# A change to a kernel

A Trainium2 kernel in raw Bass. Each change is traced through the code before it is run; then its result is given, and at the end why.

## The inputs

From the reference program:

~~~python
D_MODEL = 1024
BATCH = 1
SEQ = 1024
DEPTH = 1
CHUNK = 64
Q_BLOCK = 128
EPS = 1e-6
DA_HEADS = 4
DA_HEAD_DIM = 64
DA_V_DIM = 2 * DA_HEAD_DIM
DA_WIDTH = DA_HEADS * DA_V_DIM
ALIBI_MAX = 8.0
RET_HEADS = 4
RET_QK_DIM = 64
RET_V_DIM = 128
RET_WIDTH = RET_HEADS * RET_V_DIM
MIX_WIDTH = DA_WIDTH + RET_WIDTH
DA_Q_COLS = DA_HEADS * 2 * DA_HEAD_DIM
DA_K_COLS = DA_HEADS * 2 * DA_HEAD_DIM
DA_V_COLS = DA_WIDTH
RET_Q_COLS = RET_HEADS * RET_QK_DIM
RET_K_COLS = RET_HEADS * RET_QK_DIM
RET_V_COLS = RET_WIDTH
RET_G_COLS = RET_WIDTH
IN_COLS = DA_Q_COLS + DA_K_COLS + DA_V_COLS + RET_Q_COLS + RET_K_COLS + RET_V_COLS + RET_G_COLS
MOE_GROUPS = 4
MOE_EXPERTS_PER_GROUP = 8
MOE_EXPERTS = MOE_GROUPS * MOE_EXPERTS_PER_GROUP
MOE_TOP_K = 2
MOE_HIDDEN = 512
MOE_BLOCK = 128
N_MIXERS = 4
D_FF = 4 * D_MODEL
RMS_EPS = 1e-6
CONV_KERNEL = 31
SHORT_CONV = 3
FOX_HEADS = 16
FOX_HEAD_DIM = D_MODEL // FOX_HEADS
GLA_HEADS = 4
GLA_DK = D_MODEL // 2
GLA_DV = D_MODEL
def setup_inputs(seed=0):
    out = dict(first_inputs(seed))
    for name, value in second_inputs(seed + 1).items():
        if name != "x":
            out[name + "_2"] = value
    return out
def setup_inputs(seed=0):
    import zlib
    import numpy as np
    out = dict(_drawn_inputs(seed))
    spreads = {}
    factors = {'da_lambda_q2': 8.0,
     'router_group_b': 4.538,
     'router_expert_b': 3.091,
     'a_b_in_2': 4.532,
     'a_ln_b_2': 5.151,
     'a_b_out_2': 3.086}
    for name, (base, spread) in spreads.items():
        noise = np.random.default_rng([zlib.crc32(name.encode()), seed]).standard_normal(out[name].shape)
        drawn = base * np.exp(spread * noise) if base else spread * noise
        out[name] = __import__('jax').numpy.asarray(drawn.astype(out[name].dtype))
    for name, factor in factors.items():
        out[name] = (out[name] * factor).astype(out[name].dtype)
    return out
~~~

## The kernel

This version passes the check below. Parts that the changes do not touch are left out, as marked.

~~~python
import math
from contextlib import ExitStack
import numpy as np
import concourse.bass as bass
from concourse import mybir
F32 = mybir.dt.float32
F16 = mybir.dt.float16
BF16 = mybir.dt.bfloat16
I32 = mybir.dt.int32
ALU = mybir.AluOpType
ACT = mybir.ActivationFunctionType
AX = mybir.AxisListType
P = 128
S = 1024
D = 1024
TT = S // P
KT = D // P
NH = 4
DH = 64
DV = 128
CHUNK = 64
EPS = 1e-6
NE = 32
NG = 4
EG = NE // NG
HID = 512
DFF = 4 * D
TAPS = 31
LAMBDA_INIT = 0.8 - 0.6 * math.exp(-0.3 * 0)
WS = 64.0
IWS = 1.0 / WS
UC = 512
UK = 4
SLOTS = 4
BLK_MAX = NE + 15
NOVER = BLK_MAX - NE
PAD = TAPS - 1
DENSE_A = 16
def constants():
# ... lines 40 to 52 left out
    ar = lambda n: np.tile(np.arange(n, dtype=np.float64), (P, 1))
# ... lines 54 to 66 left out
RET_COLS = NH * P + NH * DH + NH * P + 2 * DV
M_ID, M_IO, M_IOB = 0, P, 2 * P
M_REV = M_IOB + BLK_MAX + 1
M_TOK = M_REV + NE
M_EPS = M_TOK + TT
M_ONE = M_EPS + 1
MISC_COLS = M_ONE + P
class Chain:
    def __init__(self, engine, sem, base=0):
        self.engine, self.sem, self.n, self.base = engine, sem, 0, base
    def done(self, instruction):
        self.n += 1
        instruction.then_inc(self.sem, 1)
        self.engine.wait_ge(self.sem, self.base + self.n)
def build(nc, a, out):
    with ExitStack() as ctx:
        def sb(name, cols, dt=F32, rows=P):
            return ctx.enter_context(nc.sbuf_tensor(name, [rows, cols], dt))
        def sem(name):
            return ctx.enter_context(nc.semaphore(name))
        H = sb("resid", TT * D)[:, :].rearrange("p (t d) -> p t d", t=TT)
        XTF = sb("xt", 2 * KT * S // 2)
        XH = XTF[:, 0:4096].bitcast(F16).rearrange("p (k t) -> p k t", k=KT)
        XL = XTF[:, 4096:8192].bitcast(F16).rearrange("p (k t) -> p k t", k=KT)
        stage = sb("stage", SLOTS * UK * UC)
        split = sb("split", SLOTS * 2 * UK * UC, F16)
        AR = sb("arena", 12288)
# ... lines 94 to 98 left out
        Z = sb("zone", 2304)
# ... lines 100 to 135 left out
        WORK = AR[:, 8192:12288]
# ... lines 137 to 142 left out
        XG = [XTF[:, 1024 * i:1024 * i + 1024] for i in range(2)]
# ... lines 144 to 147 left out
        YG = [[AR[:, 2048 * i + 1024 * k:2048 * i + 1024 * k + 1024] for k in range(2)] for i in range(4)]
        XO, XOT = XTF[:, 4096:5120], XTF[:, 5120:6144]
# ... lines 150 to 154 left out
        U = AR[:, 0:KT * (PAD + S)].rearrange("p (k t) -> p k t", k=KT)
# ... lines 156 to 165 left out
        xn_rows = nc.dram_tensor("xn_rows", (S, D), F32, kind="Internal").ap()
        y_rows = nc.dram_tensor("y_rows", ((BLK_MAX + 1) * P, D), F32, kind="Internal").ap()
        x2_rows = nc.dram_tensor("x2_rows", (TT, P, D), F32, kind="Internal").ap()
        PS = ctx.enter_context(nc.psum_tensor("ps", [P, 4, 512], F32))
        PT = ctx.enter_context(nc.psum_tensor("pt", [P, 4, 512], F32))
        def tpair(par):
            return PT[:, 2 * par:2 * par + 2, :].rearrange("p b (k c) -> p (b k) c", k=4)
        def wstage(s):
            return stage[:, s * 2048:(s + 1) * 2048] if s < SLOTS else AR[:, (s - 4) * 2048:(s - 3) * 2048]
        def whi(s):
            if s < SLOTS:
                return split[:, s * 4096:s * 4096 + 2048]
            return AR[:, 4096 + (s - 4) * 2048:4096 + (s - 4) * 2048 + 1024].bitcast(F16)
        def wlo(s):
            if s < SLOTS:
                return split[:, s * 4096 + 2048:(s + 1) * 4096]
            return AR[:, 4096 + (s - 4) * 2048 + 1024:4096 + (s - 3) * 2048].bitcast(F16)
        QR = AR[:, 0:2048].rearrange("p (t s) -> p t s", t=2)
        KR = AR[:, 2048:4096].rearrange("p (t s) -> p t s", t=2)
        VR = AR[:, 4096:8192].rearrange("p (t v) -> p t v", t=TT)
        SG = AR[:, 8192:12288].rearrange("p (t v) -> p t v", t=TT)
        Qh, Ql, Kh, Kl = [AR[:, 2048 * i:2048 * i + 2048].bitcast(F16).rearrange("p (h s) -> p h s", h=NH)
                          for i in range(4)]
        V = AR[:, 8192:12288].rearrange("p (t v) -> p t v", t=TT)
# ... lines 190 to 206 left out
        s_rsc = sem("ret_scores")
        s_rm = sem("ret_masked")
        s_rst = sem("ret_state")
        s_ro = sem("ret_out")
        s_rss = sem("ret_std")
# ... lines 212 to 293 left out
        def load_unit(eng, n):
            s, r = n % SLOTS, n // SLOTS
            if r:
                eng.wait_ge(s_wh[s], r)
                eng.wait_ge(s_wo[s], r)
            eng.dma_start(wstage(s), a["w_dense_a"][n]).then_inc(s_wl[s], 16)
        def split_hi(act, n):
            s, r = n % SLOTS, n // SLOTS
            act.wait_ge(s_wl[s], 16 * (r + 1))
            if r:
                g = last_group(n - SLOTS)
                act.wait_ge(s_full[g % 4], g // 4 + 1)
            nc.scalar.activation(whi(s), wstage(s), ACT.Copy, scale=WS).then_inc(s_wh[s], 1)
        def split_lo(dve, n):
            s, r = n % SLOTS, n // SLOTS
            dve.wait_ge(s_wh[s], r + 1)
            nc.vector.scalar_tensor_tensor(out=wlo(s), in0=wstage(s), scalar=WS, in1=whi(s),
                                           op0=ALU.mult, op1=ALU.subtract).then_inc(s_wo[s], 1)
        def product(pe, out_ap, lh, ll, rh, rl, start, stop):
            nc.tensor.matmul(out_ap, lh, rh, start=start, stop=False)
            nc.tensor.matmul(out_ap, lh, rl, start=False, stop=False)
            return nc.tensor.matmul(out_ap, ll, rh, start=False, stop=stop)
        def last_group(n):
            return 8 * (n // 2) + 7 if n < 12 else 62 + (n - 12) // 2
# ... lines 318 to 337 left out
        def norm_stats(act, ch, t):
            ch.done(nc.scalar.activation(junk[:, :], H[:, t, :], ACT.Square, accum_out=ss[:, t:t + 1]))
            nc.scalar.activation(std[:, t:t + 1], ss[:, t:t + 1], ACT.Sqrt, bias=eps, scale=1.0 / D)\
                .then_inc(s_std, 1)
        def xn_wait(dve, r, t):
            n = TT * r + t
            if n >= 2:
                dve.wait_ge(s_tr, n - 1)
        def norm_scale(dve, ch, r, t, nstd):
            dve.wait_ge(s_std, nstd)
            ch.done(nc.vector.reciprocal(rstd[:, t:t + 1], std[:, t:t + 1]))
            xn_wait(dve, r, t)
            nc.vector.scalar_tensor_tensor(out=xn[:, t % 2, :], in0=H[:, t, :], scalar=rstd[:, t:t + 1],
                                           in1=gb[:, :], op0=ALU.mult, op1=ALU.mult).then_inc(s_xn, 1)
        def transposes(pe, r, t, src):
            n = TT * r + t
            pe.wait_ge(s_xn, n + 1)
            if n >= 2:
                pe.wait_ge(s_xl, n - 1)
            for k in range(KT):
                i = nc.tensor.transpose(tpair(t % 2)[:, k, :], src(t, k), ident)
            i.then_inc(s_tr, 1)
        def xt_hi(act, r, t):
            act.wait_ge(s_tr, TT * r + t + 1)
            nc.scalar.activation(XH[:, :, t * P:(t + 1) * P], tpair(t % 2), ACT.Copy).then_inc(s_xh, 1)
        def xt_lo(dve, r, t):
            dve.wait_ge(s_xh, TT * r + t + 1)
            nc.vector.tensor_tensor(XL[:, :, t * P:(t + 1) * P], tpair(t % 2), XH[:, :, t * P:(t + 1) * P],
                                    ALU.subtract).then_inc(s_xl, 1)
        FM = [True, False, False, True, True, False]
        def chunk_groups(c):
            if c == 0:
                return [(4 * th + ft, ft, th) for th in range(2) for ft in range(4)]
            if FM[c]:
                return [(8 * c + 2 * ft + th, ft, th) for ft in range(4) for th in range(2)]
            return [(8 * c + t, 0, t) for t in range(TT)]
        def chunk_dest(c, ft, tk):
            tok = slice(tk * 512, tk * 512 + 512)
            return [lambda: (QR if ft < 2 else KR)[:, ft % 2, tok], lambda: VR[:, tk, :], lambda: SG[:, tk, :],
                    lambda: (Qh[:, ft, tok], Ql[:, ft, tok]), lambda: (Kh[:, ft, tok], Kl[:, ft, tok]), lambda: V[:, tk, :]][c]()
        CHUNK_SCALE = [IWS, IWS, IWS, IWS * DH ** -0.5, IWS, IWS]
        BLOCKS = [(h, i) for h in range(NH) for i in range(TT)]
        NB = len(BLOCKS)
        def aT(par):
            return XTF[:, 4096 + par * 1024:4096 + (par + 1) * 1024].rearrange("p (k q) -> p k q", k=KT)
        def PB(par, m):
            return XTF[:, (2 * par + m) * 1024:(2 * par + m + 1) * 1024]
        def SC(m):
            return PS[:, 2 * m:2 * m + 2, :].rearrange("p b c -> p (b c)")
# ... lines 387 to 392 left out
        BASE = [4, 4, 4, 4, 0, 0]
        def expert_load(sp, kind, e):
            s0 = {"up": 0, "gate": 2, "down": 4}[kind]
            for i in range(2):
                s = s0 + i
                if not (isinstance(e, int) and BASE[s] + e == 0):
                    sp.wait_ge(s_wh[s], BASE[s] + e)
                    sp.wait_ge(s_wo[s], BASE[s] + e)
                src = a["w_" + kind][bass.ds(2 * e + i, 1), :, :].rearrange("o p c -> (o p) c")
                sp.dma_start(wstage(s), src).then_inc(s_wl[s], 16)
        def expert_hi(act, s, e):
            act.wait_ge(s_wl[s], 16 * (BASE[s] + 1) + 16 * e)
            if not (isinstance(e, int) and e == 0):
                act.wait_ge([s_u, s_u, s_g, s_g, s_d[0], s_d[1]][s], e)
            nc.scalar.activation(whi(s), wstage(s), ACT.Copy, scale=WS).then_inc(s_wh[s], 1)
        def expert_lo(dve, s, e):
            dve.wait_ge(s_wh[s], BASE[s] + 1 + e)
            nc.vector.scalar_tensor_tensor(out=wlo(s), in0=wstage(s), scalar=WS, in1=whi(s),
                                           op0=ALU.mult, op1=ALU.subtract).then_inc(s_wo[s], 1)
        def expert_lo_pool(pool, e):
            s = 5
            pool.wait_ge(s_wh[s], BASE[s] + 1 + e)
            pool.sem_inc(s_seen, 1)
            nc.gpsimd.tensor_scalar(wstage(s), wstage(s), WS, None, ALU.mult).then_inc(s_sc, 1)
            pool.wait_ge(s_sc, e + 2)
            nc.gpsimd.tensor_tensor(wlo(s), wstage(s), whi(s), ALU.subtract).then_inc(s_wo[s], 1)
        def expert_product(pe, bank, s0, e, lh, ll, done, between=None):
            for i in range(2):
                s = s0 + i
                if i and between:
                    between()
                pe.wait_ge(s_wo[s], BASE[s] + 1 + e)
                for kk in range(UK):
                    k, c = i * UK + kk, slice(kk * UC, kk * UC + UC)
                    m = product(pe, bank, lh[:, k, :], ll[:, k, :], whi(s)[:, c], wlo(s)[:, c], k == 0, k == KT - 1)
            m.then_inc(done, 1)
        def overflow(eng, body):
            eng.wait_ge(s_slots, 1)
            n = eng.value_load(n_over, min_val=0, max_val=NOVER)
            with eng.If(n > 0):
                with eng.Fori(0, NOVER) as j:
                    with eng.If(j < n):
                        body(j)
        RB = BASE[0] + NE
        def load_b(sp, m):
            s, r = m % SLOTS, RB + m // SLOTS
            sp.wait_ge(s_wh[s], r)
            sp.wait_ge(s_wo[s], r)
            sp.dma_start(wstage(s), a["w_dense_b"][m]).then_inc(s_wl[s], 16)
        def last_group_b(m):
            return 77 + 16 * (m // 4) + m % 4 // 2 * 2 if m < 8 else 110 + (m - 8) // 2
        def hi_b(act, m):
            s, r = m % SLOTS, RB + m // SLOTS
            act.wait_ge(s_wl[s], 16 * (r + 1))
            if m >= SLOTS:
                g = last_group_b(m - SLOTS)
                act.wait_ge(s_full[g % 4], g // 4 + 1)
            nc.scalar.activation(whi(s), wstage(s), ACT.Copy, scale=WS).then_inc(s_wh[s], 1)
        def lo_b(dve, m):
            s, r = m % SLOTS, RB + m // SLOTS
            dve.wait_ge(s_wh[s], r + 1)
            nc.vector.scalar_tensor_tensor(out=wlo(s), in0=wstage(s), scalar=WS, in1=whi(s),
                                           op0=ALU.mult, op1=ALU.subtract).then_inc(s_wo[s], 1)
        def group_b(pe, g, units, feature_major, ft, tk):
            pe.wait_ge(s_free[g % 4], g // 4)
            for ui, m in enumerate(units):
                s, r = m % SLOTS, RB + m // SLOTS
                pe.wait_ge(s_wo[s], r + 1)
                for kk in range(UK):
                    k = ui * UK + kk
                    if feature_major:
                        c = slice(kk * UC + ft * P, kk * UC + ft * P + P)
                        t = slice(tk * 512, tk * 512 + 512)
                        i = product(pe, PS[:, g % 4, :], whi(s)[:, c], wlo(s)[:, c], XH[:, k, t], XL[:, k, t],
                                    k == 0, k == KT - 1)
                    else:
                        c = slice(kk * UC, kk * UC + UC)
                        t = slice(tk * P, tk * P + P)
                        i = product(pe, PS[:, g % 4, :], XH[:, k, t], XL[:, k, t], whi(s)[:, c], wlo(s)[:, c],
                                    k == 0, k == KT - 1)
            i.then_inc(s_full[g % 4], 1)
        RM = RB + 3
        G_MLP = 112 // 4
        NC = DFF // UC
        CONV_DVE = [(k, 0) for k in (0, 2, 3, 5, 6, 7)] + [(k, 1) for k in (0, 2, 3, 5)]
        CONV_ACT = [(1, 0), (1, 1), (4, 0), (4, 1), (7, 1), (6, 1)]
        GATED = [(k, th) for hf in range(2) for th in range(2) for k in range(4 * hf, 4 * hf + 4)]
        def gate_groups(p):
            if p not in (6, 7, 14, 15):
                return 64 + 2 * p, 65 + 2 * p
            return 64 + 2 * (p - p % 2) + p % 2, 66 + 2 * (p - p % 2) + p % 2
        def input_done(k, th):
            return GATED.index((k, th)) + 1
        def conv_in_group(g):
            for p, (k, th) in enumerate(GATED):
                if g in gate_groups(p):
                    return gate_groups(p).index(g), k, th
        def mlp_hi(act, s, c):
            act.wait_ge(s_wl[s], 16 * (RM + 1) + 16 * c)
            if isinstance(c, int) and c == 0:
                g = 110 + s // 2
                act.wait_ge(s_full[g % 4], g // 4 + 1)
            nc.scalar.activation(whi(s), wstage(s), ACT.Copy, scale=WS).then_inc(s_wh[s], 1)
        def mlp_lo(dve, s, c):
            dve.wait_ge(s_wh[s], RM + 1 + c)
            nc.vector.scalar_tensor_tensor(out=wlo(s), in0=wstage(s), scalar=WS, in1=whi(s),
                                           op0=ALU.mult, op1=ALU.subtract).then_inc(s_wo[s], 1)
        def mlp_chunks(eng, body):
            with eng.Fori(0, NC - 1) as c:
                body(c, False)
            body(NC - 1, True)
        def conv_wait(eng, x):
            if x in CONV_ACT:
                eng.wait_ge(s_ca, (TAPS - 1) * (CONV_ACT.index(x) + 1))
            else:
                eng.wait_ge(s_cd, CONV_ENDS.index(x) + 1)
        def HC(k, th):
            return H[:, 4 * th + k // 2, k % 2 * 512:k % 2 * 512 + 512]
        SUM_ORDER = [[0, 1, 2, 3, 4, 5, 6, 7], [0, 1, 2, 3, 4, 5, 7, 6]]
        SUM_PRODUCTS = [1, 1, 1, 1, 10, 2, 2, 2]
        squared = [gb[:, 512 * i:512 * i + 512] for i in range(2)]
        LN_POOL = [(), (2, 5, 7)]
        def ln_wait(eng, k, th):
            if k in LN_POOL[th]:
                eng.wait_ge(s_zp, LN_POOL[th].index(k) + 1)
            else:
                eng.wait_ge(s_z, KT * th + k + 1 - sum(x < k for x in LN_POOL[th]))
        def tap_schedule():
            left, opened, plan = list(CONV_DVE), [[], []], []
            turn = 0
            for p in list(range(len(GATED))) + [None]:
                now = len(GATED) if p is None else p + 1
                room = 10 ** 6 if p is None else TAP_ROOM.get(p, 14)
                taps_ = []
                while len(taps_) < room:
                    for x in [x for x in left if input_done(*x) <= now]:
                        if len(opened[x[1]]) < 3 - x[1]:
                            left.remove(x)
                            opened[x[1]].append((x[0], 0))
                    turn += 1
                    th = 0 if len(opened[0]) >= 2 else 1 if not opened[0] else turn % 2
                    if not opened[th]:
                        th = 1 - th
                    if not opened[th]:
                        break
                    k, j = opened[th].pop(0)
                    taps_.append((k, th, j))
                    if j + 1 < TAPS:
                        opened[th].append((k, j + 1))
                plan.append(taps_)
            return plan
        TAP_ROOM = {5: 12, 13: 12, 6: 5, 14: 5, 7: 10, 15: 3}
        LN_AFTER = 4
        seq = lambda text: [(w[0], int(w[1])) for w in (x.split(":") for x in text.split())]
        MLP_NORM_PE = seq("out:4 tr:0 tr:1 out:5 tr:2 tr:3 out:6 tr:4 out:7 tr:5 tr:6 tr:7")
        MLP_NORM_ACT = seq("stats:0 stats:1 stats:2 stats:3 hi:0 hi:1 stats:4 hi:2 hi:3 stats:5 hi:4 stats:6 hi:5 "
                           "unit:0 stats:7 unit:1 hi:6 hi:7 unit:2 unit:3")
        MLP_NORM_DVE = seq("norm:0 norm:1 out:4 lo:0 norm:2 lo:1 norm:3 out:5 lo:2 norm:4 lo:3 norm:5 out:6 lo:4 "
                           "norm:6 out:7 lo:5 unit:0 norm:7 unit:1 lo:6 lo:7 unit:2 unit:3")
        TAP_PLAN = tap_schedule()
        CONV_ENDS = [(k, th) for part in TAP_PLAN for k, th, j in part if j == TAPS - 1]
        def pairs(body, eng):
            for q in range(2):
                body(q, q, True, False)
            with eng.Fori(1, NE // 2 - 1) as k:
                for q in range(2):
                    body(2 * k + q, q, False, False)
            for q in range(2):
                body(NE - 2 + q, q, False, True)
        def first_dev(u):
            return max(1, 2 * u)
        def second_dev(u):
            return 2 * u + 3 if u < TT - 1 else 2 * TT
        off = [0]
        def work(n, *shape):
            v = WORK[:, off[0]:off[0] + n]
            off[0] += n
            if len(shape) == 2:
                return v.rearrange("p (a b) -> p a b", a=shape[0])
            if len(shape) == 3:
                return v.rearrange("p (a b c) -> p a b c", a=shape[0], b=shape[1])
            return v
        BIG = 1e38
        rL = work(TT * 36, TT, 36)
        rG, rE = rL[:, :, 0:NG], rL[:, :, NG:NG + NE]
        rgm, rgx = work(TT), work(TT)
        rgo = work(TT * NG, TT, NG)
        rex = work(TT * NG, TT, NG)
        rEm = work(TT * NE, TT, NE)
        rtmp = work(TT * NE, TT, NE)
        roh = [work(TT * NE, TT, NE) for _ in range(2)]
        rm = [work(TT), work(TT)]
        rix = work(2 * TT, 2, TT)
        rde, rgs = work(TT), work(TT)
        rM = work(TT * NE // 2).bitcast(BF16).rearrange("p (t e) -> p t e", t=TT)
        rex_t = work(1)
        rcmp = work(NE)
        rexb = work(P // 2).bitcast(BF16)
        rthr = work(8)
        rrank, rbq, rst_ = work(2 * TT, 2, TT), work(2 * TT, 2, TT), work(2 * TT, 2, TT)
        rblk, rpos, rv = work(2 * TT, 2, TT), work(2 * TT, 2, TT), work(2 * TT, 2, TT)
        rc7 = work(2 * TT * 7, 2 * TT, 7)
        rinc = work(NE)
        rov = work((NOVER + 1) * NE, NOVER + 1, NE)
        rbe = work(NOVER + 1)
        off[0] = 2700
        rA = work(2 * TT * P // 2).bitcast(F16).rearrange("p (n c) -> p n c", n=2 * TT)
        rB = junk[:, 0:TT * (BLK_MAX + 1)].bitcast(F16).rearrange("p (n c) -> p n c", n=2 * TT)
        def bc(ap, n):
            return ap.unsqueeze(2).to_broadcast([P, ap.shape[1], n])
        def router(dve, ch):
            V_ = nc.vector
            io, iob = misc[:, M_IO:M_IO + P], misc[:, M_IOB:M_IOB + BLK_MAX + 1]
            rev = misc[:, M_REV:M_REV + NE]
            tok = misc[:, M_TOK:M_TOK + TT]
            dve.wait_ge(s_lg, 1)
            ch.done(V_.scalar_tensor_tensor(
                out=rL, in0=PS[:, 0, 0:TT * 36].rearrange("p (t c) -> p t c", t=TT), scalar=IWS,
                in1=rb.unsqueeze(1).to_broadcast([P, TT, 36]), op0=ALU.mult, op1=ALU.add))
            ch.done(V_.tensor_reduce(rgm, rG, AX.X, ALU.max))
            ch.done(V_.tensor_tensor(rex, rG, bc(rgm, NG), ALU.subtract))
            V_.tensor_scalar(rgo, rex, 0.0, None, ALU.is_ge).then_inc(s_rd, 1)
            dve.wait_ge(s_rd, 1)
            ch.done(V_.tensor_tensor(rgo, rgo, rev[:, NE - NG:NE].unsqueeze(1).to_broadcast([P, TT, NG]), ALU.mult))
            ch.done(V_.tensor_reduce(rgx, rgo, AX.X, ALU.max))
            ch.done(V_.tensor_tensor(rgo, rgo, bc(rgx, NG), ALU.is_equal))
            rE4 = [rE[:, :, g * EG:(g + 1) * EG] for g in range(NG)]
            for g in range(NG):
                V_.tensor_tensor(rEm[:, :, g * EG:(g + 1) * EG], rE4[g], bc(rgo[:, :, g], EG), ALU.mult)
            ch.done(V_.tensor_scalar(rtmp[:, :, 0:NG], rgo, BIG, -BIG, ALU.mult, ALU.add))
            for g in range(NG):
                part = rEm[:, :, g * EG:(g + 1) * EG]
                i = V_.tensor_tensor(part, part, bc(rtmp[:, :, g], EG), ALU.add)
            ch.done(i)
            for k in range(2):
                if k:
                    ch.done(V_.scalar_tensor_tensor(out=rEm, in0=roh[0], scalar=-BIG, in1=rEm,
                                                    op0=ALU.mult, op1=ALU.add))
                ch.done(V_.tensor_reduce(rm[k], rEm, AX.X, ALU.max))
                ch.done(V_.tensor_tensor(roh[k], rEm, bc(rm[k], NE), ALU.is_ge))
                ch.done(V_.tensor_tensor(roh[k], roh[k], rev.unsqueeze(1).to_broadcast([P, TT, NE]), ALU.mult))
                ch.done(V_.tensor_reduce(rix[:, k, :], roh[k], AX.X, ALU.max))
                ch.done(V_.tensor_tensor(roh[k], roh[k], bc(rix[:, k, :], NE), ALU.is_equal))
            V_.tensor_tensor(rde, rm[1], rm[0], ALU.subtract).then_inc(s_rd, 1)
            ch.done(V_.tensor_scalar(rix, rix, -1.0, float(NE), ALU.mult, ALU.add))
            V_.tensor_tensor(rM, roh[0], roh[1], ALU.add).then_inc(s_rt, 1)
            dve.wait_ge(s_rx, 2)
            ch.done(V_.tensor_reduce(rgs, rex, AX.X, ALU.add))
# ... lines 641 to 717 left out
            def body(e, q, first, last):
                expert_load(sp, "up", e)
                if first and q == 0:
                    expert_load(sp, "down", e)
                if not (last and q):
                    expert_load(sp, "gate", e + 1)
                if not (first and q == 0):
                    expert_load(sp, "down", e)
# ... lines 726 to 759 left out
            def body(c, last):
                for s in range(SLOTS):
                    sp.wait_ge(s_wh[s], RM + c)
                    sp.wait_ge(s_wo[s], RM + c)
                    src = a["w_mlp"][bass.ds(SLOTS * c + s, 1), :, :].rearrange("o p c -> (o p) c")
                    sp.dma_start(wstage(s), src).then_inc(s_wl[s], 16)
# ... lines 766 to 793 left out
            def gather(e, q):
                nc.gpsimd.tensor_copy(idx[q], tok_of[:, bass.ds(e, 1)]).then_inc(s_ix, 1)
                pool.wait_ge(s_ix, e + 1)
                pool.sem_inc(s_seen, 1)
                pool.indirect_dma_start(out=XG[q], out_offset=None, in_=xn_rows,
                                        in_offset=bass.IndirectOffsetOnAxis(ap=idx[q], axis=0))\
                    .then_inc(s_gx[q], 16)
            def store(e, q):
                pool.wait_ge(s_y[0], e + 1)
                pool.wait_ge(s_y[1], e + 1)
                dst = y_rows[bass.ds(e * P, P), :]
                pool.dma_start(dst, y[q]).then_inc(s_ys[q], 16)
# ... lines 806 to 810 left out
            def body(e, q, first, last):
                if not last:
                    pool.wait_ge(s_xt, e + 2)
                    gather(e + 3, 1 - q)
                if not (first and q == 0):
                    store(e - 1, 1 - q)
                if not last:
                    expert_lo_pool(pool, e + 1)
# ... lines 819 to 861 left out
        def _(act):
# ... lines 863 to 910 left out
            def t_evac(b):
                par = b % 2
                act.wait_ge(s_at, b + 1)
                if b >= 2:
                    act.wait_ge(s_ao, b - 1)
                n = min(4, BLOCKS[b][1] + 1)
                nc.scalar.activation(aT(par)[:, 0:n, :], tpair(0)[:, 0:n, :], ACT.Copy).then_inc(s_aea, 1)
            def o_evac(b):
                h, i = BLOCKS[b]
                act.wait_ge(s_ao, b + 1)
                nc.scalar.activation(H[:, i, h * DV:(h + 1) * DV], PT[:, 2 + b % 2, 0:DV], ACT.Copy,
                                     scale=rows_rec[:, 2 * b:2 * b + 1])
                nc.scalar.activation(gb[:, b % 8 * DV:b % 8 * DV + DV], PT[:, 2 + b % 2, 0:DV],
                                     ACT.Square, scale=rows_rec[:, 2 * b:2 * b + 1],
                                     accum_out=ssA[:, h * TT + i:h * TT + i + 1]).then_inc(s_aoe, 1)
            for b in range(NB + 2):
                if b < NB:
                    W = P * (BLOCKS[b][1] + 1)
# ... lines 929 to 963 left out
            def xe_hi(e, q):
                act.wait_ge(s_xt, e + 1)
                nc.scalar.activation(xeh[q], tpair(0), ACT.Copy).then_inc(s_xeh, 1)
# ... lines 967 to 1022 left out
            def gated(g):
                i, k, th = conv_in_group(g)
                p = GATED.index((k, th))
                if p >= 2 and i == 0:
                    act.wait_ge(s_cu, p - 1)
                act.wait_ge(s_full[g % 4], g // 4 + 1)
                dst, fn = ((av, ACT.Identity), (sv, ACT.Sigmoid))[i]
                nc.scalar.activation(dst[p % 2], PS[:, g % 4, :], fn, bias=b_in[:, 8 * i + k:8 * i + k + 1],
                                     scale=IWS).then_inc(s_free[g % 4], 1)
# ... lines 1032 to 1048 left out
            def products(most, inputs=len(GATED)):
                for _ in range(most):
                    if todo and input_done(*CONV_ACT[todo[0][0]]) <= inputs:
                        product_tap(*todo.pop(0))
# ... lines 1053 to 1063 left out
            def squares(x):
                k, th = x
                while x in CONV_ACT and todo and todo[0][0] <= CONV_ACT.index(x):
                    products(1)
                conv_wait(act, x)
                q = KT * th + SUM_ORDER[th].index(k)
                if q >= 2:
                    act.wait_ge(s_st, q - 1)
                nc.scalar.activation(squared[q % 2], HC(k, th), ACT.Square).then_inc(s_sq, 1)
# ... lines 1073 to 1091 left out
            for m, k in enumerate(SUM_ORDER[0]):
                squares((k, 0))
                products(SUM_PRODUCTS[m])
            silus(0, 1)
            while todo:
# ... lines 1097 to 1132 left out
        def _(dve):
# ... lines 1134 to 1192 left out
            def update(n):
                dve.wait_ge(s_ro, n + 1)
                if n == 0:
                    nc.vector.tensor_copy(state, PT[:, n % 2, 256:512]).then_inc(s_rst, 1)
                else:
                    ch.done(nc.vector.tensor_tensor(state, state, cdec, ALU.mult))
                    nc.vector.tensor_tensor(state, PT[:, n % 2, 256:512], state, ALU.add).then_inc(s_rst, 1)
            def mix(n):
                dve.wait_ge(s_rss, n + 1)
                ch.done(nc.vector.reciprocal(rst4, std4))
                for h in range(NH):
                    hs = slice(h * DV, (h + 1) * DV)
                    i = nc.vector.scalar_tensor_tensor(
                        out=H[:, n, 512 + h * DV:512 + (h + 1) * DV], in0=PT[:, 2 + n % 2, hs],
                        scalar=rst4[:, h:h + 1], in1=SG[:, n, hs], op0=ALU.mult, op1=ALU.mult)
                i.then_inc(s_rmix, 1)
# ... lines 1209 to 1218 left out
            for b in range(NB + 1):
                if b:
                    q, i = b - 1, BLOCKS[b - 1][1]
                    W = P * (i + 1)
# ... lines 1223 to 1229 left out
                if b < NB:
                    W = P * (BLOCKS[b][1] + 1)
# ... lines 1232 to 1281 left out
            def xe_lo(e, q):
                dve.wait_ge(s_xeh, e + 1)
                nc.vector.tensor_tensor(xel[q], tpair(0), xeh[q], ALU.subtract).then_inc(s_xel, 1)
# ... lines 1285 to 1320 left out
            def over(j):
                dve.wait_ge(s_os, j + 1)
                nc.vector.tensor_tensor(sO, PS[:, 0, :], sO, ALU.mult).then_inc(s_og, 1)
                dve.wait_ge(s_og, j + 1)
                dve.wait_ge(s_ou, 6 * j + 4)
                nc.vector.tensor_tensor(hO, PS[:, 1, :], sO, ALU.mult).then_inc(s_oh, 1)
# ... lines 1327 to 1390 left out
            def out_tile(t, part):
                if part == 0:
                    dve.wait_ge(s_x[t], 48)
                    dve.wait_ge(s_bo, 16)
                    ch.done(nc.vector.tensor_tensor(H[:, t, :], H[:, t, :], bo, ALU.add))
                g, c = 96 + 2 * t + part, slice(part * 512, part * 512 + 512)
                dve.wait_ge(s_full[g % 4], g // 4 + 1)
                nc.vector.scalar_tensor_tensor(out=H[:, t, c], in0=PS[:, g % 4, :], scalar=IWS, in1=H[:, t, c],
                                               op0=ALU.mult, op1=ALU.add).then_inc(s_free[g % 4], 1)
# ... lines 1400 to 1407 left out
                centred = {}
                def centre(k):
                    nc.vector.tensor_tensor(HC(k, th), HC(k, th), mean[:, hs], ALU.subtract).then_inc(s_dve, 1)
                    ch.n += 1
                    centred[k] = ch.n
                for k in mine[0:2]:
                    centre(k)
                dve.wait_ge(s_rd2, th + 1)
                nc.vector.reciprocal(rdev[:, hs], rdev[:, hs]).then_inc(s_rv, 1)
                dve.wait_ge(s_rv, th + 1)
                for k in range(KT + 2):
                    if k in mine:
                        dve.wait_ge(s_dve, centred[k])
                        nc.vector.tensor_tensor(HC(k, th), HC(k, th), rdev[:, hs], ALU.mult).then_inc(s_z, 1)
                        if mine.index(k) + 2 < len(mine):
                            centre(mine[mine.index(k) + 2])
                    if k >= 2:
                        q = KT * th + k - 2
                        dve.wait_ge(s_ch, q + 1)
                        nc.vector.tensor_tensor(XL[:, k - 2, hs], silu[q % 3], XH[:, k - 2, hs], ALU.subtract)\
                            .then_inc(s_cl, 1)
            rest = list(TAP_PLAN[-1])
            while any(th == 0 for _, th, _ in rest):
                tap(*rest.pop(0))
            for _ in range(LN_AFTER):
                tap(*rest.pop(0))
            layer_norm(0)
            for i in range(TT):
                for _ in range(7):
                    if rest:
                        tap(*rest.pop(0))
                out_tile(i // 2, i % 2)
            while rest:
                tap(*rest.pop(0))
            layer_norm(1)
            dve.wait_ge(s_gain, 80)
            for what, t in MLP_NORM_DVE:
                if what == "out":
                    out_tile(t, 0)
                    out_tile(t, 1)
                elif what == "norm":
                    norm_scale(dve, ch, 4, t, 4 * TT + 2 + t)
                elif what == "lo":
                    xt_lo(dve, 4, t)
                else:
                    mlp_lo(dve, t, 0)
            def body(c, last):
                for j in range(9):
                    if j < 8:
                        dve.wait_ge(s_free[j % 4], G_MLP + 6 * c + j // 4 + 1)
                        nc.vector.tensor_tensor(relu2[j % 2], relu[j % 2], relu[j % 2], ALU.mult).then_inc(s_relu, 1)
                    if j:
                        h = j - 1
                        dve.wait_ge(s_mh, 8 * c + j)
                        dve.wait_ge(s_relu, 8 * c + j)
                        nc.vector.tensor_tensor(HTl[:, h % 4, (h // 4) * 512:(h // 4) * 512 + 512], relu2[h % 2],
                                                HTh[:, h % 4, (h // 4) * 512:(h // 4) * 512 + 512], ALU.subtract)\
                            .then_inc(s_ml, 1)
                if not last:
                    for s in (0, 1):
                        mlp_lo(dve, s, c + 1)
                for j in range(8, 24):
                    t, n = (j - 8) // 2, j % 2
                    hs = slice(n * 512, n * 512 + 512)
                    dve.wait_ge(s_full[j % 4], G_MLP + 6 * c + j // 4 + 1)
                    nc.vector.scalar_tensor_tensor(out=H[:, t, hs], in0=PS[:, j % 4, :], scalar=IWS, in1=H[:, t, hs],
                                                   op0=ALU.mult, op1=ALU.add).then_inc(s_free[j % 4], 1)
                if not last:
                    for s in (2, 3):
                        mlp_lo(dve, s, c + 1)
            mlp_chunks(dve, body)
        @block.tensor
        def _(pe):
            pe.wait_ge(s_misc, 16)
            from_xn = lambda t, k: xn[:, t % 2, k * P:(k + 1) * P]
            for t in range(TT // 2):
                transposes(pe, 0, t, from_xn)
            def chunk(c):
                gs = chunk_groups(c)
                for g, ft, tk in gs:
                    if c == 0:
                        pe.wait_ge(s_xl, TT if tk else TT // 2)
                    group(pe, g, (2 * c, 2 * c + 1), FM[c], ft, tk)
                    if g < TT // 2:
                        transposes(pe, 0, TT // 2 + g, from_xn)
                if c == 0:
                    pe.wait_ge(s_const, 16 * 8)
            for c in range(3):
                chunk(c)
            for b in range(4):
                pe.wait_ge(s_free[b], 6)
            def scores(n):
                par, blk = n % 2, slice(n * P, (n + 1) * P)
                if n >= 2:
                    pe.wait_ge(s_rm, n - 1)
                    pe.wait_ge(s_rst, n - 1)
                for h in range(NH):
                    t, r = h // 2, slice(DH * (h % 2), DH * (h % 2) + DH)
                    nc.tensor.matmul(PS[:, 2 * par + h % 2, t * P:(t + 1) * P], KR[r, t, blk], QR[r, t, blk],
                                     start=True, stop=True)
                for t in range(2):
                    i = nc.tensor.transpose(PT[:, par, t * P:(t + 1) * P], KR[:, t, blk], ident)
                i.then_inc(s_rsc, 1)
            def outputs(n):
                par = n % 2
                pe.wait_ge(s_rm, n + 1)
                if n:
                    pe.wait_ge(s_rst, n)
                for h in range(NH):
                    t, r0 = h // 2, DH * (h % 2)
                    nc.tensor.matmul(PT[r0:r0 + DH, par, 256 + t * DV:256 + (t + 1) * DV], ktok[par][:, h * DH:(h + 1) * DH],
                                     VR[:, n, h * DV:(h + 1) * DV], start=True, stop=True)
                if n >= 2:
                    pe.wait_ge(s_rmix, n - 1)
                for h in range(NH):
                    t, j = h // 2, 2 * (h % 2) + h // 2
                    o = PT[:, 2 + par, h * DV:(h + 1) * DV]
                    i = nc.tensor.matmul(o, sT[par][:, j * P:(j + 1) * P], VR[:, n, h * DV:(h + 1) * DV],
                                         start=True, stop=n == 0)
                    if n:
                        i = nc.tensor.matmul(o, qd[par][:, h * P:(h + 1) * P], state[:, t * DV:(t + 1) * DV],
                                             start=False, stop=True)
                i.then_inc(s_ro, 1)
            for n in range(TT + 1):
                if n < TT:
                    scores(n)
                if n:
                    outputs(n - 1)
            for c in range(3, 6):
                if c == 3:
                    pe.wait_ge(s_rm, TT)
                    pe.wait_ge(s_rst, TT)
                    pe.wait_ge(s_rmix, TT)
                chunk(c)
            for b in range(4):
                pe.wait_ge(s_free[b], 12)
            def att_scores(b):
                h, i = BLOCKS[b]
                W = P * (i + 1)
                qs = slice(i * P, (i + 1) * P)
                for m in range(2):
                    r = slice(m * DH, (m + 1) * DH)
                    if b:
                        pe.wait_ge(s_ae, 2 * (b - 1) + m + 1)
                    for c0 in range(0, W, 512):
                        n = min(512, W - c0)
                        o = SC(m)[:, c0:c0 + n]
                        diag = c0 + n == W
                        ks = slice(c0, c0 + n)
                        nc.tensor.matmul(o, Qh[r, h, qs], Kh[r, h, ks], start=True, stop=False)
                        nc.tensor.matmul(o, Qh[r, h, qs], Kl[r, h, ks], start=False, stop=False)
                        nc.tensor.matmul(o, Ql[r, h, qs], Kh[r, h, ks], start=False, stop=False)
                        j = nc.tensor.matmul(o, pos_q[:, h, :], pos_k[:, S - W + c0:S - W + c0 + n],
                                             start=False, stop=not diag)
                        if diag:
                            j = nc.tensor.matmul(SC(m)[:, W - P:W], identb, corr[:, h, :], start=False, stop=True)
                    j.then_inc(s_as, 1)
            def att_transposes(b):
                i = BLOCKS[b][1]
                pe.wait_ge(s_aa, b + 1)
                if b:
                    pe.wait_ge(s_aea, b)
                    pe.wait_ge(s_aed, late(b))
                for k in range(i + 1):
                    j = nc.tensor.transpose(tpair(0)[:, k, :], PB(b % 2, 0)[:, k * P:(k + 1) * P], ident)
                j.then_inc(s_at, 1)
            def late(b):
                return sum(1 for q in range(b) if BLOCKS[q][1] >= 4)
            def att_out(b):
                h, i = BLOCKS[b]
                pe.wait_ge(s_aea, b + 1)
                pe.wait_ge(s_aed, late(b + 1))
                if b >= 2:
                    pe.wait_ge(s_aoe, b - 1)
                for k in range(i + 1):
                    j = nc.tensor.matmul(PT[:, 2 + b % 2, 0:DV], aT(b % 2)[:, k, :], V[:, k, h * DV:(h + 1) * DV],
                                         start=k == 0, stop=k == i)
                j.then_inc(s_ao, 1)
            for b in range(NB + 2):
                if b < NB:
                    att_scores(b)
                if 1 <= b <= NB:
                    att_transposes(b - 1)
                if b >= 2:
                    att_out(b - 2)
            mixed = lambda t, k: xn[:, t % 2, k * P:(k + 1) * P] if k < 4 else H[:, t, k * P:(k + 1) * P]
            for t in range(2):
                transposes(pe, 1, t, mixed)
            for t in range(TT + 2):
                if t < TT:
                    pe.wait_ge(s_xl, TT + t + 1)
# ... lines 1599 to 1604 left out
                if t >= 2:
                    transposes(pe, 2, t - 2, from_xn)
            pe.wait_ge(s_rws, 1)
            pe.wait_ge(s_xl, 3 * TT)
# ... lines 1609 to 1621 left out
            for j in range(TT):
                i = nc.tensor.matmul(PS[0:NE, 2, 0:1], rM[:, j, :], onesb[:, 0:1], start=j == 0, stop=j == TT - 1)
            i.then_inc(s_rp, 1)
            pe.wait_ge(s_rt, 2)
            nc.tensor.matmul(PS[:, 3, 0:NE], rexb[0:NE, :], tri[0:NE, 0:NE], start=True, stop=True)
            nc.tensor.matmul(PS[:, 3, NE:2 * NE], rexb[0:NE, :], tri[0:NE, 0:NE], start=True, stop=False)
            nc.tensor.matmul(PS[:, 3, NE:2 * NE], rexb[0:NE, :], identb[0:NE, 0:NE], start=False, stop=True)\
                .then_inc(s_rp, 1)
            pe.wait_ge(s_rt, 3)
            for n in range(2 * TT):
                i = nc.tensor.matmul(PS[:, 0, 0:BLK_MAX + 1], rA[:, n, :], rB[:, n, :],
                                     start=n == 0, stop=n == 2 * TT - 1)
            i.then_inc(s_rp, 1)
            def x_transposes(e, q):
                pe.wait_ge(s_gx[q], 16 * (e // 2 + 1) if isinstance(e, int) else 8 * (e - q) + 16)
                if not (isinstance(e, int) and e == 0):
                    pe.wait_ge(s_xel, e)
                for k in range(KT):
                    i = nc.tensor.transpose(tpair(0)[:, k, :], XG[q][:, k * P:(k + 1) * P], ident)
                i.then_inc(s_xt, 1)
            pe.wait_ge(s_slots, 1)
            for q in range(2):
                x_transposes(q, q)
            pe.wait_ge(s_xel, 1)
            expert_product(pe, PS[:, 0, :], 2, 0, xeh[0], xel[0], s_g)
            def h_transposes(e, very_first):
                pe.wait_ge(s_h, e + 1)
                if not very_first:
                    pe.wait_ge(s_hl, e)
                for k in range(4):
                    i = nc.tensor.transpose(PS[:, 3, k * P:(k + 1) * P], hbuf[:, k * P:(k + 1) * P], ident)
                i.then_inc(s_ht, 1)
            def body(e, q, first, last):
                if not (first and q == 0):
                    pe.wait_ge(s_h, e)
                expert_product(pe, PS[:, 2, :], 0, e, xeh[q], xel[q], s_u)
                if not (last and q):
                    if not (first and q == 0):
                        pe.wait_ge(s_t, e)
                    pe.wait_ge(s_xel, e + 2)
                    expert_product(pe, PS[:, 1 - q, :], 2, e + 1, xeh[1 - q], xel[1 - q], s_g,
                                   between=lambda: h_transposes(e, first and q == 0))
                else:
                    h_transposes(e, False)
                if not last:
                    x_transposes(e + 2, q)
                pe.wait_ge(s_hl, e + 1)
                for i in range(2):
                    s = 4 + i
                    pe.wait_ge(s_wo[s], BASE[s] + 1 + e)
                    if not (first and q == 0):
                        pe.wait_ge(s_y[i], e)
                    for k in range(UK):
                        c = slice(k * UC, k * UC + UC)
                        m = product(pe, PT[:, 2 + i, :], hTh[:, k, :], hTl[:, k, :], whi(s)[:, c], wlo(s)[:, c],
                                    k == 0, k == UK - 1)
                    m.then_inc(s_d[i], 1)
            pairs(body, pe)
            def over(j):
                for c in (s_h, s_t, s_hl, s_xel, s_y[0], s_y[1]):
                    pe.wait_ge(c, NE)
                pe.wait_ge(s_ox, 16 * j + 16)
                for k in range(KT):
                    i = nc.tensor.transpose(tpair(0)[:, k, :], XO[:, k * P:(k + 1) * P], ident)
                i.then_inc(s_ot, 1)
                pe.wait_ge(s_oc, 2 * j + 1)
                for u in range(6):
                    pe.wait_ge(s_ow, 96 * j + 16 * u + 16)
                    if u == 4:
                        pe.wait_ge(s_oh, j + 1)
                        for k in range(4):
                            i = nc.tensor.transpose(PS[:, 3, k * P:(k + 1) * P], hO[:, k * P:(k + 1) * P], ident)
                        i.then_inc(s_ot, 1)
                        pe.wait_ge(s_oc, 2 * j + 2)
                    for kk in range(UK):
                        c = slice(kk * UC, kk * UC + UC)
                        if u < 4:
                            k = u % 2 * UK + kk
                            i = nc.tensor.matmul(PS[:, u // 2, :], XOT[:, k * P:(k + 1) * P], wO[:, c],
                                                 start=k == 0, stop=k == KT - 1)
                        else:
                            i = nc.tensor.matmul(PT[:, u - 2, :], hOT[:, kk * P:(kk + 1) * P], wO[:, c],
                                                 start=kk == 0, stop=kk == UK - 1)
                    i.then_inc(s_ou, 1)
                pe.wait_ge(s_oy, j + 1)
            overflow(pe, over)
            for t in range(TT // 2):
                transposes(pe, 3, t, from_xn)
            for c in (s_h, s_t, s_hl):
                pe.wait_ge(c, NE)
            for g in range(64, 96):
                i, k, th = conv_in_group(g)
                pe.wait_ge(s_xl, 3 * TT + (TT if th else TT // 2))
                u = 4 * (k // 4) + 2 * i
                group_b(pe, g, (u, u + 1), True, k % 4, th)
                if g < 68:
                    transposes(pe, 3, TT // 2 + g - 64, from_xn)
            ones = misc[:, M_ONE:M_ONE + P]
            def sums(th):
                for n, k in enumerate(SUM_ORDER[th]):
                    conv_wait(pe, (k, th))
                    nc.tensor.matmul(PT[:, 2 * th, :], ones, HC(k, th), start=n == 0, stop=n == KT - 1)
                    pe.wait_ge(s_sq, KT * th + n + 1)
                    nc.tensor.matmul(PT[:, 2 * th + 1, :], ones, squared[n % 2], start=n == 0, stop=n == KT - 1)\
                        .then_inc(s_st, 1)
            def out_groups(t):
                pe.wait_ge(s_cl, KT if t < TT // 2 else 2 * KT)
                for c in range(2):
                    group_b(pe, 96 + 2 * t + c, (8 + 2 * c, 9 + 2 * c), False, 0, t)
            sums(0)
            for t in range(TT // 2):
                out_groups(t)
            sums(1)
            for what, t in MLP_NORM_PE:
                if what == "out":
                    out_groups(t)
                else:
                    transposes(pe, 4, t, from_xn)
            def body(c, last):
                for j in range(8):
                    th, ft = j // 4, j % 4
                    if j % 4 == 0:
                        pe.wait_ge(s_xl, 4 * TT + (th + 1) * TT // 2)
                    pe.wait_ge(s_free[j % 4], G_MLP + 6 * c + j // 4)
                    for s in range(2):
                        pe.wait_ge(s_wo[s], RM + 1 + c)
                        for kk in range(UK):
                            k = s * UK + kk
                            cs = slice(kk * UC + ft * P, kk * UC + ft * P + P)
                            ts = slice(th * 512, th * 512 + 512)
                            i = product(pe, PS[:, j % 4, :], whi(s)[:, cs], wlo(s)[:, cs], XH[:, k, ts], XL[:, k, ts],
                                        k == 0, k == KT - 1)
                    i.then_inc(s_full[j % 4], 1)
                for j in range(8, 24):
                    t, n = (j - 8) // 2, j % 2
                    s = 2 + n
                    pe.wait_ge(s_free[j % 4], G_MLP + 6 * c + j // 4)
                    pe.wait_ge(s_wo[s], RM + 1 + c)
                    pe.wait_ge(s_ml, 8 * c + (4 if t < 4 else 8))
                    ts = slice(t * P, (t + 1) * P)
                    for k in range(UK):
                        cs = slice(k * UC, k * UC + UC)
                        i = product(pe, PS[:, j % 4, :], HTh[:, k, ts], HTl[:, k, ts], whi(s)[:, cs], wlo(s)[:, cs],
                                    k == 0, k == UK - 1)
                    i.then_inc(s_full[j % 4], 1)
            mlp_chunks(pe, body)
def unit_layout(w):
    k, n = w.shape
    u = w.reshape(k // (UK * P), UK, P, n // UC, UC).transpose(3, 0, 2, 1, 4)
    return u.reshape(-1, P, UK * UC)
def by_channel(v):
    return v.reshape(-1, P).T
def expert_layout(w):
    return np.concatenate([unit_layout(v) for v in w])
def kernel(**inputs):
    import concourse.bacc as _bacc
    from concourse.bass_utils import run_bass_kernel_spmd as _run
    f = {k: np.ascontiguousarray(v) for k, v in inputs.items()}
    w_in = unit_layout(f["w_in"][0])
    order = [3, 4, 5, 0, 1, 2]
    w_ai = unit_layout(f["a_w_in_2"][0])
    NCH = DFF // UC
    w_a = np.concatenate([w_in[2 * c:2 * c + 2] for c in order] + [unit_layout(f["w_out"][0])])
    arrays = {
        "x": f["x"].reshape(TT, P, D),
        "gains": np.concatenate([f["attn_norm_g"], f["ffn_norm_g"], f["final_norm_g"][None], f["mix_norm_2"],
                                 f["mlp_norm_2"], f["a_b_out_2"]]),
        "lambdas": np.concatenate([f["da_lambda_q1"], f["da_lambda_k1"], f["da_lambda_q2"], f["da_lambda_k2"]]),
        "subln_g": f["da_subln_g"],
        "w_dense_a": w_a,
        "router_w": np.concatenate([f["router_group_w"][0], f["router_expert_w"][0]], axis=1)
        .reshape(KT, P, NG + NE).transpose(1, 0, 2).reshape(P, -1),
        "router_b": np.concatenate([f["router_group_b"], f["router_expert_b"]], axis=1),
        "conv_tables": np.concatenate([
            f["a_conv_w_2"][0].reshape(TAPS, KT, P).transpose(2, 1, 0).reshape(P, -1),
            by_channel(f["a_conv_b_2"]), by_channel(f["a_ln_g_2"]), by_channel(f["a_ln_b_2"]),
            by_channel(f["a_b_in_2"])], axis=1),
        "w_dense_b": np.concatenate([w_ai[0:2], w_ai[4:6], w_ai[2:4], w_ai[6:8], unit_layout(f["a_w_out_2"][0])]),
        "w_mlp": np.concatenate([unit_layout(f["mlp_w1_2"][0]).reshape(NCH, 2, P, UK * UC),
                                 unit_layout(f["mlp_w2_2"][0]).reshape(2, NCH, P, UK * UC).transpose(1, 0, 2, 3)],
                                axis=1).reshape(-1, P, UK * UC),
        "w_gate": expert_layout(f["expert_w_gate"][0]),
        "w_up": expert_layout(f["expert_w_up"][0]),
        "w_down": expert_layout(f["expert_w_down"][0]),
        **constants(),
    }
    nc = _bacc.Bacc("TRN2", target_bir_lowering=False, num_devices=1)
    sent, aps = {}, {}
    for name, value in arrays.items():
        value = np.ascontiguousarray(value)
        sent["in_" + name] = value
        aps[name] = nc.dram_tensor("in_" + name, value.shape, mybir.dt.from_np(value.dtype),
                                   kind="ExternalInput").ap()
    out = nc.dram_tensor("out_0", (S, D), F32, kind="ExternalOutput").ap()
# ... lines 1816 to 1819 left out
~~~

## The check

Each version is built for the chip and then run in the instruction-level simulator with its race detector on. The run must end, and the outputs must be finite and agree with the reference within bounds. A version can fail by a data race, a semaphore race, a deadlock, NaN or inf, wrong values, a read of memory that it has not written, or a refusal by the build. The simulator fills memory that was never written with NaN and refuses most reads of bytes that still belong to an earlier tile.

## Change 1, to the kernel above

~~~diff
--- before.py
+++ after.py
@@ -509,7 +509,7 @@
         def HC(k, th):
             return H[:, 4 * th + k // 2, k % 2 * 512:k % 2 * 512 + 512]
         SUM_ORDER = [[0, 1, 2, 3, 4, 5, 6, 7], [0, 1, 2, 3, 4, 5, 7, 6]]
-        SUM_PRODUCTS = [1, 1, 1, 1, 10, 2, 2, 2]
+        SUM_PRODUCTS = [1, 1, 1, 6, 6, 2, 2, 3]
         squared = [gb[:, 512 * i:512 * i + 512] for i in range(2)]
         LN_POOL = [(), (2, 5, 7)]
         def ln_wait(eng, k, th):
@@ -542,7 +542,7 @@
                 plan.append(taps_)
             return plan
         TAP_ROOM = {5: 12, 13: 12, 6: 5, 14: 5, 7: 10, 15: 3}
-        LN_AFTER = 4
+        LN_AFTER = 0
         seq = lambda text: [(w[0], int(w[1])) for w in (x.split(":") for x in text.split())]
         MLP_NORM_PE = seq("out:4 tr:0 tr:1 out:5 tr:2 tr:3 out:6 tr:4 out:7 tr:5 tr:6 tr:7")
         MLP_NORM_ACT = seq("stats:0 stats:1 stats:2 stats:3 hi:0 hi:1 stats:4 hi:2 hi:3 stats:5 hi:4 stats:6 hi:5 "
@@ -1500,7 +1500,6 @@
                 par, blk = n % 2, slice(n * P, (n + 1) * P)
                 if n >= 2:
                     pe.wait_ge(s_rm, n - 1)
-                    pe.wait_ge(s_rst, n - 1)
                 for h in range(NH):
                     t, r = h // 2, slice(DH * (h % 2), DH * (h % 2) + DH)
                     nc.tensor.matmul(PS[:, 2 * par + h % 2, t * P:(t + 1) * P], KR[r, t, blk], QR[r, t, blk],
@@ -1714,8 +1713,8 @@
                 pe.wait_ge(s_xl, 3 * TT + (TT if th else TT // 2))
                 u = 4 * (k // 4) + 2 * i
                 group_b(pe, g, (u, u + 1), True, k % 4, th)
-                if g < 68:
-                    transposes(pe, 3, TT // 2 + g - 64, from_xn)
+                for t in {64: (4,), 65: (5, 6), 66: (7,)}.get(g, ()):
+                    transposes(pe, 3, t, from_xn)
             ones = misc[:, M_ONE:M_ONE + P]
             def sums(th):
                 for n, k in enumerate(SUM_ORDER[th]):
~~~

### Trace

1. The hunks in order.
 - `SUM_PRODUCTS` goes from `[1,1,1,1,10,2,2,2]` to `[1,1,1,6,6,2,2,3]`: ACT's product taps between `squares`.
 - `LN_AFTER` goes from 4 to 0: DVE taps issued before `layer_norm(0)`.
 - `scores(n)` loses `pe.wait_ge(s_rst, n - 1)`. It concerns PS banks 2·par and 2·par+1, PT bank `par`, and `s_rst`.
 - Round-3 transposes of tiles 4..7 move from after g = 64, 65, 66, 67 to after 64, 65, 65, 66. They use `tpair`, `s_xn`, `s_xl` and `s_tr`.

2. `SUM_PRODUCTS`: `products(most)` stops when `todo` is empty or the next input is not done. With the default `inputs=len(GATED)`, every input counts as done. The totals are 20 and 22, so only the split of an in-order list moves. `squares` still forces the taps of its own block first: `while x in CONV_ACT and todo and todo[0][0] <= CONV_ACT.index(x)`. `while todo:` drains the rest. The body of `product_tap` is left out, so its hand-off to the adder cannot be counted here.

3. `LN_AFTER = 0`: the preceding `while any(th == 0 ...)` still issues every th = 0 tap before `layer_norm(0)`. The four skipped taps are th = 1 taps, and they remain in `rest`. The loop `for _ in range(7): if rest: tap(...)` and then `while rest:` issue them in the same order before `layer_norm(1)`. `CONV_ENDS` comes from `TAP_PLAN`, which does not use `LN_AFTER`, so the `s_cd` targets hold. Do the sums for th = 0 need one of the deferred taps? `sums(0)` waits only on `conv_wait(pe, (k, 0))`, so no.

4. `scores(n)`: which accesses did the removed wait order? PE runs scores(0), scores(1), outputs(0), scores(2), outputs(1), scores(3), outputs(2), and so on.
 - For n = 2, par = 0. The remaining wait is `s_rm >= 1`.
 - `scores(2)` then writes PS banks 0 and 1, and by `nc.tensor.transpose(PT[:, par, t * P:(t + 1) * P], ...)` it writes PT bank 0, columns 0..255, all 128 partitions.
 - Just before it, `outputs(0)` wrote PT bank 0, columns 256..511, and ended with `i.then_inc(s_ro, 1)`.
 - On DVE, `update(0)` does `dve.wait_ge(s_ro, 1)`, then `tensor_copy(state, PT[:, 0, 256:512])`, and increments `s_rst`.

5. Can `s_rm` stand in for `s_rst`? `outputs(0)` itself waits `s_rm >= 1`, so that count is reached before `s_ro` becomes 1, hence before `update(0)` can start. The wait left in `scores(2)` is already satisfied at that point and says nothing about `update(0)`. Most of the masked step is left out, but `outputs` places its count before the update whatever its body is.

6. Does another wait close it? `outputs(0)` has no `s_rst` wait (`if n:`) and no `s_rmix` wait. `outputs(1)` waits `s_rst >= 1`, but it follows `scores(2)` in the PE stream. Nothing between `outputs(0)` and the PT writes of `scores(2)` waits for DVE's read.

7. Middle trip, n = 5, par = 1. The last `s_rst` wait on PE is in `outputs(3)`, value 3, which covers updates 0..2. `update(3)` reads `PT[:, 1, 256:512]` after `s_ro >= 4`. `scores(5)` follows `outputs(3)` and transposes into PT bank 1. `s_rmix >= 2` in `outputs(3)` concerns mix(1), not update(3). The removed value was 4, precisely update(3). The last trip, n = 7, leaves update(5) uncovered in the same way.

8. Are disjoint columns enough? 256 fp32 columns are half of a 2 KiB bank, and both accesses span all four quadrants of one bank. The Trainium skill's PSUM page says a TensorE write and a VectorE read of one bank and quadrant at once is a `PSUM_COLLISION`, disjoint columns included, and that guarding must be by bank × quadrant. The bytes of update's source are not overwritten by these transposes, so the exposure is a bank conflict rather than a plain overwrite. The four score matmuls before the transposes give only time, not an order.

9. Transposes in round 3: tile 6 has n = 30 and waits `s_xn >= 31` and `s_xl >= 29`; tile 7 waits `s_xn >= 32` and `s_xl >= 30`. The guards travel with the call, and `tpair` reuse stays ordered. Groups 64..71 are th = 0 and need only `3 * TT + TT // 2`; th = 1 starts at g = 72, after all tiles. The DVE and ACT order around groups 64..67 is left out, so a new circular wait cannot be ruled in or out from print.

10. Weighing: the printed lines leave PE's writes to PT bank n%2 and `update(n-2)`'s read of that bank unordered, for every n from 2 to 7. That fault comes early, before any code the other hunks touch. The numbers would probably stay right, since the columns are disjoint, so the expected report is a PSUM bank conflict from the race detector. A stall from the moved transposes is a lesser and later possibility.

Verdict before the run: it fails with a data race (chance of passing: 7 in 100).

### Result

The version failed with a data race.

~~~text
PsumBankConflict: PSUM bank conflict (core 0): DVE READ(pt) and the earlier PE WRITE(pt) both use PSUM bank 4, partitions 0-31, and nothing orders them: the earlier instruction is PE instruction #666 and engine DVE is only synchronized with PE instructions through #660.
Prior Instruction I-6381 :  PE Matmult out=[dt.float32@pt_set+128:[[2048, 128], [1, 128]]] in=[dt.float32@misc_set:[[473, 128], [1, 128]], dt.float32@arena_set+3328:[[12288, 128], [1, 128]]] start_tensor_calc=True stop_tensor_calc=True is_transpose=True tile_size=(128, 128) tile_position=(0, 0)  update:S[ret_scores]++1
Current Instruction I-3352 : DVE TensorCopy wait:S[ret_out]>=1 out=[dt.float32@junk_set:[[1024, 128], [1, 256]]] in=[dt.float32@pt_set+256:[[2048, 128], [1, 256]]]  update:S[ret_state]++1
~~~

## Trying a fix

Steps 4 to 6 found it: PE #666 is the second transpose of `scores(2)`, DVE's `TensorCopy` is `update(0)`, and #660 ends `outputs(0)`. The repair must order only the transposes after `update(n-2)`; the score matmuls, in PS, can stay free of `s_rst`.

~~~diff
--- before.py
+++ after.py
@@ -1505,4 +1505,6 @@
                     nc.tensor.matmul(PS[:, 2 * par + h % 2, t * P:(t + 1) * P], KR[r, t, blk], QR[r, t, blk],
                                      start=True, stop=True)
+                if n >= 2:
+                    pe.wait_ge(s_rst, n - 1)
                 for t in range(2):
                     i = nc.tensor.transpose(PT[:, par, t * P:(t + 1) * P], KR[:, t, blk], ident)
~~~

Before its transposes, `scores(n)` now waits for updates 0 to n-2, so bank n%2 is free of DVE's read. Those updates' own waits on PE are only for outputs already issued, so a cycle is unlikely. The score matmuls rely on `s_rm` for their PS banks, likely enough since `outputs` relies on it alone for `sT`. The larger risk is later: tile 7 transposed before group 67 could stall if left-out DVE work puts its norm behind that group. Chance of passing: 77 in 100.

The patched version passed the check.

The run confirms that ordering only PE's transposes after `update(n-2)` clears the conflict; the patched version was not run on a chip. It cures the fault. The score matmuls stay free of `s_rst`, as the change wanted, and only the overlap of the transposes with that update is given up. That `s_rm` covers their PS banks was called likely, since the masked step is left out. No hunk is proven alone.

## Why change 1 failed

The deciding rule comes from the Trainium skill's PSUM page, and the message agrees: guard by bank × quadrant, since a TensorE write against a VectorE access collides even at disjoint columns. Before the change, `pe.wait_ge(s_rst, n - 1)` gave these lines that order. On a chip an overlap in time raises `PSUM_COLLISION` and can give the read wrong data. Whether this pair overlaps there is not run.

The trace in hindsight. The forecast was right. Steps 4 to 6 decided it, and step 8 added the bank rule. The recount agrees: totals 20 and 22; at n = 5 the removed value was 4, covering update(3); tile 6 waits 31 and 29, tile 7 waits 32 and 30. Step 10's guess that the numbers would stay right is not run, and the skill page's account of colliding reads speaks against relying on it on a chip. Step 3 is false where it says that `sums(0)` waits only on `conv_wait(pe, (k, 0))`: it also waits `pe.wait_ge(s_sq, KT * th + n + 1)`, a count that ACT's `squares` raises after its own `conv_wait` on the same block. Neither printed `conv_wait` for th = 0 names a deferred tap, but `squares` also runs `product_tap`, whose body is left out. Steps 2, 5 and 9 touched left-out code. The patched version keeps the other three hunks, so the stall left open in step 9 did not occur there, in the simulator.

To carry over. When a wait is dropped ahead of an access to a PSUM bank, list every access, read or write, that another engine makes to the same quadrants of that bank, disjoint columns included. Then check whether a remaining wait follows that access's completion, or was already met before the access could start.
